# A change to a kernel

A Trainium2 kernel in raw Bass. Each change is traced through the code before it is run; then its result is given, and at the end why.

## The inputs

From the reference program:

~~~python
D_MODEL = 1024
BATCH = 1
SEQ = 256
DEPTH = 2
D_FF = 3 * D_MODEL
FFN_CONV = 3
N_BRANCH = 3
LRU_WIDTH = D_MODEL // 2
LRU_BLOCKS = 8
LRU_BLOCK_DIM = LRU_WIDTH // LRU_BLOCKS
LRU_CONV = 4
LRU_C = 8.0
DIFF_HEADS = 4
DIFF_HEAD_DIM = D_MODEL // 16
DIFF_WIDTH = DIFF_HEADS * 2 * DIFF_HEAD_DIM
ROT_DIM = DIFF_HEAD_DIM // 4
ROPE_THETA = 500000.0
Q_BLOCK = 128
RWKV_HEAD_DIM = 64
RWKV_WIDTH = D_MODEL // 2
RWKV_HEADS = RWKV_WIDTH // RWKV_HEAD_DIM
DECAY_LORA = 64
AAA_LORA = 64
GATE_LORA = 128
MV_LORA = 32
RWKV_COLS = 3 * RWKV_WIDTH + DECAY_LORA + AAA_LORA + GATE_LORA
NORM_EPS = 1e-6
SUBLN_EPS = 1e-5
GN_EPS = 64e-5
O_LX = N_BRANCH * D_MODEL
O_LY = O_LX + LRU_WIDTH
O_Q = O_LY + LRU_WIDTH
O_K = O_Q + DIFF_WIDTH
O_V = O_K + DIFF_WIDTH
O_RW = O_V + DIFF_WIDTH
IN_COLS = O_RW + RWKV_COLS
kernel_name = "hybrid_rglru_diffattn_rwkv7_adaln_block"
~~~

The reference program's inputs, by name, type and shape:

~~~text
x: float32 [1, 256, 1024]
c: float32 [1, 1024]
positions: int32 [1, 256]
w_mod: float32 [2, 1024, 6144]
b_mod: float32 [2, 6144]
norm1_g: float32 [2, 1024]
norm2_g: float32 [2, 1024]
final_g: float32 [1024]
w_in: float32 [2, 1024, 7424]
w_merge_a: float32 [2, 512, 1024]
w_merge_b: float32 [2, 512, 1024]
w_merge_c: float32 [2, 512, 1024]
w_out: float32 [2, 1024, 1024]
lru_conv_w: float32 [2, 4, 512]
lru_conv_b: float32 [2, 512]
lru_wa: float32 [2, 8, 64, 64]
lru_ba: float32 [2, 8, 64]
lru_wx: float32 [2, 8, 64, 64]
lru_bx: float32 [2, 8, 64]
lru_lambda: float32 [2, 512]
diff_lq1: float32 [2, 64]
diff_lk1: float32 [2, 64]
diff_lq2: float32 [2, 64]
diff_lk2: float32 [2, 64]
diff_subln_g: float32 [2, 128]
rwkv_mu: float32 [2, 1792]
rwkv_w0: float32 [2, 512]
rwkv_w2: float32 [2, 64, 512]
rwkv_a0: float32 [2, 512]
rwkv_a2: float32 [2, 64, 512]
rwkv_g2: float32 [2, 128, 512]
rwkv_kk: float32 [2, 512]
rwkv_ka: float32 [2, 512]
rwkv_rk: float32 [2, 8, 64]
rwkv_lnx_g: float32 [2, 512]
rwkv_lnx_b: float32 [2, 512]
rwkv_v0: float32 [1, 512]
rwkv_v1: float32 [1, 1024, 32]
rwkv_v2: float32 [1, 32, 512]
rwkv_vmu: float32 [1, 32]
ffn_up: float32 [2, 1024, 6144]
ffn_conv_w: float32 [2, 3, 6144]
ffn_conv_b: float32 [2, 6144]
ffn_down: float32 [2, 3072, 1024]
~~~

## The kernel

This version passes the check below. Parts that the changes do not touch are left out, as marked.

~~~python
import math
from contextlib import ExitStack
import numpy as np
import concourse.bass as bass
from concourse import mybir
ALU = mybir.AluOpType
ACT = mybir.ActivationFunctionType
F32 = mybir.dt.float32
F32R = mybir.dt.float32r
I32 = mybir.dt.int32
AX_X = mybir.AxisListType.X
P = 128
D = 1024
S = 256
L = 2
KT = D // P
W = 512
WT = W // P
# ... lines 19 to 21 left out
RW, LR, AT, GA, OU, UP, DN, PAIRS = 0, 7, 11, 17, 35, 39, 63, 75
GATES, MERGE = 12, GA + 12
MLP = PAIRS - UP
FIRST = 16
SLOTS = 4
PAIR = 2048
_NAMES = [("n1g", 8), ("n2g", 8), ("bmod", 48), ("mu", 14), ("w0", 4), ("a0", 4), ("v0", 4), ("ba", 4), ("bx", 4),
          ("kk", 4), ("ka", 4), ("rk", 4), ("lng", 4), ("lnb", 4), ("vmu", 1), ("sub", 1), ("cw", 16), ("cb", 4),
          ("lam", 4), ("fw", 144), ("fb", 48), ("fg", 8), ("cc", 8)]
COL, NP = {}, 0
for _n, _w in _NAMES:
    COL[_n] = NP
# ... lines 34 to 42 left out
WL, WG, WA, WX = 0, 512, 1024, 1536
# ... lines 44 to 65 left out
def row_of(g):
    l, k = divmod(g, PAIRS)
    if GA <= k < OU:
        kind, n, k0, _ = UNITS[max(u for u, unit in enumerate(UNITS) if unit[2] <= k)]
        return PAIRS * l + (GA + 2 * n + k - k0 if kind == "gate" else MERGE + n)
    return g
def banks_of(g):
# ... lines 73 to 78 stand in the diff
def _emptied():
    count, out = [0] * 4, []
    for g in range(L * PAIRS):
        out.append(list(count))
        if not DN <= g % PAIRS < PAIRS - 4:
            for b in banks_of(g):
                count[b] += 1
    return out
EMPTIED = _emptied()
def added(n):
# ... lines 89 to 101 stand in the diff
    steps = [("ak", 0, 0, 4), ("ak", 1, 0, 5), ("n", 0, 0, 6), ("n", 1, 0, 7), ("nt", 0, 0, 4), ("nt", 1, 0, 5)]
    other = 6
    for v in range(len(LEVELS)):
# ... lines 105 to 116 left out
def trunk_kernel(nc, wmain, wmod, small, v1v2, params, consts, lqk, x_t, positions, y_t):
    ctx = ExitStack()
    with ctx:
# ... lines 120 to 123 left out
        X = sb("X", [P, KT, S])
# ... lines 125 to 131 left out
        PR = sb("PR", [P, L, NP])
# ... lines 133 to 147 left out
        GG = sb("GG", [P, WT, S])
        BON = sb("BON", [P, WT, S])
# ... lines 150 to 153 left out
        YB = sb("YB", [P, WT, S])
# ... lines 155 to 178 left out
        RT = sb("RT", [P, S])
        CM = sb("CM", [P, NCOMP, CH])
        mod = sb("mod", [P, 12, KT])
        Acol = sb("Acol", [P, KT])
# ... lines 183 to 188 left out
        ps = ctx.enter_context(nc.psum_tensor("ps", [P, 8, 512], F32))
# ... lines 190 to 218 left out
        def col(l, name, i=0, n=1):
            return PR[:, l, COL[name] + i:COL[name] + i + n]
# ... lines 221 to 228 left out
        def chunk_of(buf, l, x):
# ... lines 230 to 232 left out
            at = slice(2 * P * j, 2 * P * j + 2 * P)
            if kind == "merge":
                return buf[:, s, :].rearrange("p (m c) -> p m c", m=4)[:, :, at]
            two = buf[:, s:s + 2, :] if s < 3 else buf[:, 0:4:3, :]
            return two.rearrange("p s (m c) -> p s m c", m=2)[:, :, :, at]
# ... lines 238 to 252 left out
        def every_other(ap, odd):
            if len(ap.shape) == 2:
# ... lines 255 to 261 stand in the diff
        s_m = [sem(f"mod_block_landed{i}") for i in range(2)]
        s_first = [sem(f"first_mod_blocks_landed{i}") for i in range(8)]
        s_pr, s_x = sem("parameters_landed"), sem("x_landed")
# ... lines 265 to 267 left out
        bank_free = [sem(f"bank_free{i}") for i in range(4)]
# ... lines 269 to 273 left out
        step = sem("dve_step")
        astep = sem("act_step")
        lora_z, lora_t, lora_mm, lora_act = sem("lora_shifted"), sem("lora_activated"), sem("lora_products"), sem("lora_read")
        zv_up, zv_ready, vf_moved, v_ready = sem("value_lora_up"), sem("value_lora_shifted"), sem("v_first_moved"), sem("v_ready")
        kk_raw, kk_sq, kk_mm, kk_rt = sem("kk_raw"), sem("kk_squared"), sem("kk_summed"), sem("kk_rooted")
        kk_used = sem("kk_root_used")
        rk_ready, bon_mm, bon_ready = sem("bonus_terms"), sem("bonus_summed"), sem("bonus_ready")
# ... lines 281 to 310 left out
        gg_ready, gn_kk = sem("norm_gains_gated"), sem("centred_gated")
        c_ready = sem("c_activated")
        x_tile, out_half = sem("residual_first_tile"), sem("out_first_tile")
# ... lines 314 to 320 left out
        n_step, n_astep = [0], [0]
        def tick(n):
            n[0] += 1
            return 1
        block = ctx.enter_context(nc.Block())
        @block.sync
        def _(sp):
            sp.dma_start(PR[:, :, :], params).then_inc(s_pr, 16)
            for g in range(8):
                sp.dma_start(first_blocks(g), wmod[2 * g:2 * g + 2].rearrange("n p d -> p n d")).then_inc(s_first[g], 16)
                if g == 1:
                    sp.dma_start(X[:, :, :], x_t).then_inc(s_x, 16)
# ... lines 333 to 337 left out
            def pair(g):
                if g >= PAIRS and g < PAIRS + SLOTS:
                    sp.wait_ge(lo_ready, 2 * (g - UP - SLOTS + 1))
# ... lines 341 to 343 left out
            for l in range(L):
# ... lines 345 to 352 left out
                for i in range(2):
                    for par in range(2):
                        at = WA + W * i
# ... lines 356 to 371 left out
                with sp.Fori(1, (PAIRS - UP) // 4) as i:
                    for q in range(4):
                        g0 = PAIRS * l + UP + q
# ... lines 375 to 381 left out
        def _(pool):
# ... lines 383 to 388 left out
            def mod_blocks(a, b):
                for n in range(a, b):
                    if n >= FIRST + 2:
# ... lines 392 to 394 left out
            for l in range(L):
                m0 = FIRST + 48 * l
                mod_blocks(m0 + 2 * l, m0 + 26)
                for n in range(4):
# ... lines 399 to 401 left out
                    pool.wait_ge(bank_free[b], EMPTIED[g][b] + 1)
# ... lines 403 to 411 left out
        def _(act):
# ... lines 413 to 415 left out
            A(sm[:, CSIL:CSIL + 8], PR[:, 0, COL["cc"]:COL["cc"] + 8], ACT.Tanh, scale=0.5).then_inc(pre_act, 1)
            def squares(n, a=0, b=KT):
# ... lines 418 to 421 left out
                for m in range(a, b):
                    if n and m % 2 == 0:
# ... lines 424 to 430 stand in the diff
                act.wait_ge(x_ss, n + 1)
                A(RT[:, :], ps[:, 4, 0:S], ACT.Ln, bias=sm[:, EPS6:EPS6 + 1], scale=1.0 / D).then_inc(astep, tick(n_astep))
                act.wait_ge(astep, n_astep[0])
                A(RT[:, :], RT[:, :], ACT.Exp, scale=-0.5).then_inc(x_rt, 1)
            def shifts(n, u):
                for m in range(KT):
# ... lines 437 to 439 left out
                    if n % 2:
                        if m == 0:
                            act.wait_ge(pair_done, PAIRS * (n // 2) + OU)
# ... lines 443 to 445 left out
            def evac(l, k, out, func=ACT.Identity, scale=1.0):
                g = PAIRS * l + k
                act.wait_ge(pair_done, g + 1)
                return A(out, duo(g % 4), func, scale=scale).then_inc(bank_free[g % 4], 1)
            for l in range(L):
                squares(2 * l)
                shifts(2 * l, 1 if l == 0 else 7)
                if l == 0:
# ... lines 454 to 459 left out
                    A(SIN[:, :], RT[:, :], ACT.Sin).then_inc(pre_act, 1)
# ... lines 461 to 470 left out
                for i, (dst, h) in enumerate(((LD, 0), (AB, 4))):
                    act.wait_ge(lora_mm, 3 * l + i + 1)
                    for j in range(4):
                        A(dst[:, j, :], duo(4 + 2 * i + j // 2)[:, j % 2, :], ACT.Tanh, scale=0.5,
                          bias=PH[:, l, h + j:h + j + 1]).then_inc(lora_act, 1)
# ... lines 476 to 478 left out
                for b in range(2):
                    A(GG[:, 2 * b:2 * b + 2, :], duo(4 + b), ACT.Copy).then_inc(lora_act, 1)
# ... lines 481 to 496 left out
                if l:
                    act.wait_ge(zv_up, 1)
                    A(RT[0:32, :], ps[0:32, 6, 0:S], ACT.Copy).then_inc(zv_up, 1)
                    act.wait_ge(zv_up, 3)
                    for j in range(4):
                        A(E[:, j, :], duo(6 + j // 2)[:, j % 2, :], ACT.Tanh, scale=0.5,
                          bias=PH[:, l, 8 + j:9 + j]).then_inc(zv_up, 1)
# ... lines 504 to 530 left out
                def gate_out(u):
# ... lines 532 to 536 left out
                    for t, b in enumerate(unit_banks(u)):
# ... lines 538 to 543 left out
                        i.then_inc(bank_free[b], 1)
# ... lines 545 to 554 left out
                for k in range(AT, AT + 6):
# ... lines 556 to 559 left out
                    A(R[:, 2 * (k - AT):2 * (k - AT) + 2, :], duo(g % 4), ACT.Identity).then_inc(bank_free[g % 4], 1)
# ... lines 561 to 629 left out
                A(YH[:, :, :], YB[:, :, :], ACT.Copy).then_inc(yh_ready, 1)
# ... lines 631 to 677 left out
                def high(i, n, early=False):
                    b = (g0 + n) % 4
                    act.wait_ge(s_w[b], i * 16 + 16 * ((g0 + n) // 4 + 1))
                    for h in range(2):
                        part = slice(h * D, h * D + D)
                        if early:
                            act.wait_ge(pair_done, PAIRS * l + OU)
# ... lines 685 to 695 left out
                def begin(i, q, first=False):
# ... lines 697 to 700 left out
                    for t in range(2):
                        j = i * 4 + (q + FT * t)
                        A(UB[:, q % 2, t, :], duo(b)[:, t, :], ACT.Identity, scale=PR[:, l, bass.ds(j + (COL["fw"] + 96), 1)],
                          bias=PR[:, l, bass.ds(j + COL["fb"], 1)]).then_inc(u_begun, 1)
# ... lines 705 to 732 left out
        def _(dve):
            V = nc.vector
            def after():
                dve.wait_ge(step, n_step[0])
# ... lines 737 to 744 left out
            def derived():
                dve.wait_ge(s_par, 64)
                for n in range(L):
                    V.tensor_scalar(PH[:, n, :], PR[:, n, COL["w0"]:COL["w0"] + 20], 0.5, None, ALU.mult).then_inc(step, tick(n_step))
# ... lines 749 to 759 left out
                for n, out in enumerate((red, YA[:, 1, :])):
                    after()
                    V.tensor_scalar(k1, ang, 1.0 / SQ2PI, 0.25 * n, ALU.mult, ALU.add).then_inc(step, tick(n_step))
                    after()
                    V.tensor_scalar(k1, k1, MAGIC, None, ALU.add).then_inc(step, tick(n_step))
                    after()
                    V.tensor_scalar(k1, k1, -MAGIC, None, ALU.add).then_inc(step, tick(n_step))
                    after()
                    V.scalar_tensor_tensor(out, k1, -C1, ang, ALU.mult, ALU.add).then_inc(step, tick(n_step))
                    after()
                    V.scalar_tensor_tensor(out, k1, -C2, out, ALU.mult, ALU.add).then_inc(step, tick(n_step))
                    after()
                    V.scalar_tensor_tensor(out, k1, -C3, out, ALU.mult, ALU.add).then_inc(step, tick(n_step))
                    after()
                    V.tensor_scalar(out, out, 0.5 * math.pi * n, PI_IN, ALU.add, ALU.min).then_inc(step, tick(n_step))
                    after()
                    V.tensor_scalar(out, out, -PI_IN, None, ALU.max).then_inc(pre_dve, 1)
                dve.wait_ge(pre_act, 4)
                for n in range(L):
                    lam = col(n, "lam", 0, 4)
                    V.tensor_tensor(sm[:, NLAM + n:NLAM + n + 1], sm[:, 25 + 2 * n:26 + 2 * n], sm[:, 24 + 2 * n:25 + 2 * n],
                                    ALU.subtract).then_inc(step, tick(n_step))
                    after()
                    V.tensor_scalar(sm[:, NLAM + n:NLAM + n + 1], sm[:, NLAM + n:NLAM + n + 1], -lambda_init(n), None,
                                    ALU.add).then_inc(step, tick(n_step))
                    V.tensor_scalar(sm[:, SUBG + n:SUBG + n + 1], col(n, "sub"), 1.0 - lambda_init(n), None, ALU.mult).then_inc(step, tick(n_step))
                    V.tensor_scalar(sm[:, N8 + 4 * n:N8 + 4 * n + 4], lam, -1.0, 0.0, ALU.mult, ALU.max).then_inc(step, tick(n_step))
                    after()
                    V.tensor_tensor(sm[:, N8 + 4 * n:N8 + 4 * n + 4], sm[:, N8 + 4 * n:N8 + 4 * n + 4], sm[:, 48 + 4 * n:52 + 4 * n],
                                    ALU.add).then_inc(step, tick(n_step))
                    after()
                    V.tensor_scalar(sm[:, N8 + 4 * n:N8 + 4 * n + 4], sm[:, N8 + 4 * n:N8 + 4 * n + 4], -4.0, None,
                                    ALU.mult).then_inc(step, tick(n_step))
                after()
                dve.wait_ge(pre_act, 6)
            def mod_block(n):
                u, kt = divmod(n, 8)
                if n < FIRST:
                    dve.wait_ge(s_first[n // 2], 16)
                    block = first_blocks(n // 2)[:, n % 2, :]
                else:
                    dve.wait_ge(s_m[n % 2], 16 * ((n - FIRST) // 2 + 1))
# ... lines 802 to 809 left out
                                           ALU.mult, ALU.add).then_inc(mod_used, 1)
            def mod_vector(u):
                dve.wait_ge(mod_mm, u + 1)
# ... lines 813 to 821 stand in the diff
                    mod_block(beside[0])
                    beside[0] += 1
            def norm_gain(gain, u):
                dve.wait_ge(mod_ready, u + 1)
                V.scalar_tensor_tensor(Acol[:, :], mod[:, u, :], 1.0, gain, ALU.add, ALU.mult).then_inc(step, tick(n_step))
            def norm(n, A_):
# ... lines 828 to 834 stand in the diff
                V.tensor_tensor(dst[:, :, 1:S], src[:, :, 0:S - 1], src[:, :, 1:S], ALU.subtract).then_inc(step, tick(n_step))
                V.tensor_scalar(dst[:, :, 0:1], src[:, :, 0:1], -1.0, None, ALU.mult).then_inc(step, tick(n_step))
                after()
                for j in range(n):
                    i = V.scalar_tensor_tensor(dst[:, j, :], dst[:, j, :], col(l, "mu", mu + j), src[:, j, :], ALU.mult, ALU.add)
# ... lines 840 to 843 left out
            for l in range(L):
                if l == 0:
                    norm_gain(col(l, "n1g", 0, 8), 0)
                norm(2 * l, Acol)
                if l == 0:
                    derived()
                dve.wait_ge(bank_free[(PAIRS * l) % 4], EMPTIED[PAIRS * l][(PAIRS * l) % 4] + 1)
                shift(G[:, 0:2, :], YA[:, 0:2, :], 2, l, 0, lora_z)
                mod_beside(2)
                for k in (1, 2):
                    g = PAIRS * l + k
                    dve.wait_ge(bank_free[g % 4], EMPTIED[g][g % 4] + 1)
                shift(G[:, 2:6, :], K_, 4, l, 2)
                after()
                for j in range(4):
                    V.tensor_scalar(KK[:, j, :], K_[:, j, :], col(l, "kk", j), None, ALU.mult).then_inc(kk_raw, 1)
                if l:
                    V.tensor_copy(VF, V_).then_inc(vf_moved, 1)
                mod_beside(2)
                dve.wait_ge(lora_act, 10 * l + 8)
                V.tensor_scalar(AB[:, :, :], AB[:, :, :], 0.5, 0.5, ALU.mult, ALU.add).then_inc(step, tick(n_step))
                V.tensor_scalar(LD, LD, -0.5 * EM05, -0.5 * EM05, ALU.mult, ALU.add).then_inc(step, tick(n_step))
                after()
                for j in range(4):
                    V.tensor_tensor_scan(CUM[:, j, :], C[:, RESET:RESET + S], LD[:, j, :], 0.0, ALU.mult, ALU.add).then_inc(step, tick(n_step))
                for k in (3, 4):
                    g = PAIRS * l + k
                    dve.wait_ge(bank_free[g % 4], EMPTIED[g][g % 4] + 1)
                shift(G[:, 6:10, :], R_, 4, l, 6)
                mod_beside(2)
                after()
# ... lines 875 to 877 left out
                after()
                V.tensor_tensor(cum4, cum4, along(mids, CH), ALU.subtract).then_inc(step, tick(n_step))
                after()
# ... lines 881 to 883 left out
                for j in range(4):
                    V.tensor_scalar(BON[:, j, :], AB[:, j, :], -1.0, col(l, "ka", j), ALU.add, ALU.mult).then_inc(step, tick(n_step))
                after()
                V.scalar_tensor_tensor(K_, BON[:, :, :], 1.0, K_, ALU.add, ALU.mult).then_inc(step, tick(n_step))
                after()
                mod_beside(2)
                def half_pairs_low(a, b):
                    for y in range(a, b):
                        s = (PAIRS * l + LR + y // 2) % 4
                        part = slice(y % 2 * D, y % 2 * D + D)
                        dve.wait_ge(ph_ready, 2 * (GA - LR) * l + y + 1)
                        V.tensor_tensor(RLO[:, s, part], ring[:, s, part], half_high(y).bitcast(F32), ALU.subtract).then_inc(pl_ready, 1)
                half_pairs_low(0, 2)
                dve.wait_ge(pair_done, PAIRS * l + LR)
                if l:
                    dve.wait_ge(zv_up, 1)
                for i, high in enumerate((HG0, HG1)):
                    dve.wait_ge(hg_ready, 2 * l + i + 1)
# ... lines 902 to 907 stand in the diff
                if l:
                    dve.wait_ge(vf_moved, 1)
                shift(G[:, 10:14, :], V_, 4, l, 10)
                after()
                for j in range(4):
# ... lines 913 to 925 stand in the diff
                    after()
                    V.tensor_tensor(E[:, :, :], E[:, :, :], VF, ALU.mult).then_inc(v_ready, 1)
                    dve.wait_ge(v_ready, 1)
                    V.tensor_tensor(V_, V_, E[:, :, :], ALU.add).then_inc(v_ready, 1)
                half_pairs_low(4, 6)
                mod_beside(2)
                half_pairs_low(6, 7)
# ... lines 933 to 935 left out
                half_pairs_low(7, 8)
                dve.wait_ge(kk_rt, 2 * (l + 1))
                V.tensor_tensor(KK[:, :, :], KK[:, :, :], E[:, :, :], ALU.mult).then_inc(kk_used, 1)
                V.tensor_tensor(LRA, CUM, LD, ALU.subtract).then_inc(cm_ready, 1)
                dve.wait_ge(kk_used, l + 1)
                V.tensor_tensor(AB[:, :, :], AB[:, :, :], KK[:, :, :], ALU.mult).then_inc(step, tick(n_step))
                half_pairs_low(8, 10)
# ... lines 943 to 945 left out
                for b in range(2):
                    V.tensor_tensor(BON[:, 2 * b:2 * b + 2, :], duo(6 + b), V_[:, 2 * b:2 * b + 2, :], ALU.mult).then_inc(bon_ready, 1)
                half_pairs_low(10, 12)
# ... lines 949 to 952 left out
                after()
# ... lines 954 to 956 left out
                half_pairs_low(12, 14)
                for k in (LR, LR + 1):
                    g = PAIRS * l + k
                    dve.wait_ge(bank_free[g % 4], EMPTIED[g][g % 4] + 1)
                for j in range(4):
                    V.tensor_scalar(XC[:, j, :], ZX[:, j, :], col(l, "cw", 12 + j), col(l, "cb", j), ALU.mult, ALU.add).then_inc(step, tick(n_step))
                for d in (1, 2, 3):
                    if d == 3:
                        half_pairs_low(14, 16)
                    after()
                    for j in range(4):
                        i = V.scalar_tensor_tensor(XC[:, j, d:S], ZX[:, j, 0:S - d], col(l, "cw", 4 * (3 - d) + j), XC[:, j, d:S],
# ... lines 969 to 973 left out
                for b in range(4):
                    g = PAIRS * l + AT + b
                    dve.wait_ge(bank_free[g % 4], EMPTIED[g][g % 4] + 1)
# ... lines 977 to 981 left out
                    V.tensor_tensor(tmp, duo(4 + b), over(SIN[:, :], 2), ALU.mult).then_inc(rope_mul, 1)
                    V.tensor_tensor(qk, qk, over(COS[:, :], 2), ALU.mult).then_inc(step, tick(n_step))
# ... lines 984 to 1000 stand in the diff
                    V.tensor_tensor(chunk_of(RLO, l, x), chunk_of(ring, l, x), chunk_high(x).bitcast(F32), ALU.subtract).then_inc(wl_ready, 1)
                def gated(p):
# ... lines 1003 to 1007 left out
                    for b in unit_banks(v):
                        dve.wait_ge(bank_free[b], EMPTIED[gv][b] + 1)
                    for t, b in enumerate(unit_banks(u)):
                        gate = gate_cols(min(p // 2, 1), t, half)
                        V.scalar_tensor_tensor(gate, gate, 1.0, ps[:, b, :], ALU.add, ALU.mult).then_inc(bank_free[b], 1)
                    if p >= 4:
                        for t, b in enumerate(unit_banks(u)):
                            acc = gate_cols(0, t, half)
                            dve.wait_ge(mg_ready, 4 * l + 2 * half + t + 1)
                            dve.wait_ge(bank_free[b], EMPTIED[g][b] + 1)
# ... lines 1018 to 1024 left out
                def branch_low(n, out, y, high):
                    dve.wait_ge(yh_ready, 4 * l + n + 1)
                    V.tensor_tensor(out, y, high.bitcast(F32), ALU.subtract).then_inc(yl_ready, 1)
                def read_scores(tt):
# ... lines 1029 to 1045 left out
                    after()
                    V.tensor_scalar(sm[:, MX:MX + 8], sm[:, MX:MX + 8], -0.125, None, ALU.mult).then_inc(mx_ready, 1)
                def weights(tt):
# ... lines 1049 to 1052 left out
                    after()
# ... lines 1054 to 1056 left out
                        V.tensor_scalar(sc[:, 0, h, :], sc[:, 0, h, :], sm[:, ls + h:ls + h + 1], None, ALU.mult).then_inc(step, tick(n_step))
                    after()
                    for h in range(4):
# ... lines 1060 to 1065 stand in the diff
                    dve.wait_ge(lr_act, 8 * l + j + 1)
                    V.tensor_scalar(LRA[:, j, :], LRA[:, j, :], 1.0, sm[:, N8 + 4 * l + j:N8 + 4 * l + j + 1], ALU.add, ALU.mult).then_inc(la_ready, 1)
                dve.wait_ge(lr_act, 8 * (l + 1))
# ... lines 1069 to 1072 left out
                after()
# ... lines 1074 to 1078 left out
                after()
                for j in range(4):
                    V.tensor_tensor_scan(ZX[:, j, :], E[:, j, :], LRI[:, j, :], 0.0, ALU.mult, ALU.add).then_inc(step, tick(n_step))
                after()
                for k in (LR + 2, LR + 3):
                    g = PAIRS * l + k
                    dve.wait_ge(bank_free[g % 4], EMPTIED[g][g % 4] + 1)
# ... lines 1086 to 1096 left out
                for n, b in enumerate((7, 4)):
                    dve.wait_ge(as_rt, 2 * l + n + 1)
                    e = E[:, 2 * n:2 * n + 2, :]
                    V.scalar_tensor_tensor(YB[:, 2 * n:2 * n + 2, :], duo(b), sm[:, SUBG + l:SUBG + l + 1], e,
                                           ALU.mult, ALU.mult).then_inc(yb_ready, 1)
                dve_chunks(16, 17)
                mod_vector(6 * l + 3)
                dve_chunks(17, 18)
                def blocks_of_two(at, src, mask, odd):
                    m = over(every_other(small_mask(mask), odd), 8)
                    return V.tensor_tensor(E[:, at, :].rearrange("p (j n) -> p j n", j=8), every_other(src, odd), m, ALU.mult)
# ... lines 1108 to 1110 left out
                for n, (kind, par, v, b) in enumerate(STEPS):
# ... lines 1112 to 1116 left out
                    elif kind == "nt":
                        blocks_of_two(par, oct(b), M_U1, 1).then_inc(t_ev, 1)
                        if par:
# ... lines 1120 to 1124 left out
                            for p2 in range(2):
                                for at, T_, odd in ((p2, TTm[:, p2], 1), (2 + p2, Tm[:, p2], 0)):
                                    if at >= 2:
                                        dve.wait_ge(step, n_step[0] - 1 + p2)
                                    V.tensor_tensor(every_other(T_, odd), every_other(T_, odd),
                                                    E[:, at, :].rearrange("p (j n) -> p j n", j=8), ALU.add).then_inc(t_init, 1)
                            dve_chunks(18, 19)
                    elif kind == "m":
                        V.tensor_tensor(Mm[:, par], oct(b), over(small_mask(LEVELS[v]), 8), ALU.mult).then_inc(t_ev, 1)
                        if par == 1 and v == 0:
                            branch_low(1, YBL[:, :, :], YB[:, :, :], YH[:, :, :])
                        elif par == 1 and v != 2:
                            dve_chunks((0, 20, 0, 23, 25)[v], (0, 21, 0, 24, 26)[v])
                    else:
                        T_ = (TTm if kind == "x" else Tm)[:, par]
                        V.tensor_tensor(T_, T_, oct(b), ALU.add).then_inc(t_ev, 1)
                        if par == 1 and v < 4:
                            if (kind, v) in (("x", 0), ("xt", 1), ("x", 2), ("xt", 3)):
                                dve_chunks((19, 21, 22, 24)[v], (20, 22, 23, 25)[v])
                            mod_beside(1)
# ... lines 1145 to 1149 left out
                for c in range(NCH):
# ... lines 1151 to 1154 left out
                    if c < NCH - 1:
# ... lines 1156 to 1159 left out
                        else:
                            dve.wait_ge(st_ready, 3 * l + c)
                            V.tensor_tensor(ST, ST, quad(5), ALU.add).then_inc(step, tick(n_step))
# ... lines 1163 to 1168 stand in the diff
                    V.scalar_tensor_tensor(o, duo(4 + b), -1.0 / 64, o, ALU.mult, ALU.add).then_inc(gn_c, 1)
                dve.wait_ge(gg_ready, 8 * (l + 1))
                for b in range(2):
                    dve.wait_ge(gn_c, 2 * l + b + 1)
                    V.tensor_tensor(KK[:, 2 * b:2 * b + 2, :], AB[:, 2 * b:2 * b + 2, :], GG[:, 2 * b:2 * b + 2, :], ALU.mult).then_inc(gn_kk, 1)
                dve_chunks(29, 32)
                for b in range(2):
# ... lines 1176 to 1180 left out
                    V.tensor_tensor(AB[:, 2 * b:2 * b + 2, :], k_, BON[:, 2 * b:2 * b + 2, :], ALU.add).then_inc(yc_ready, 1)
# ... lines 1182 to 1185 left out
                def out_low(j):
                    dve.wait_ge(oh_ready, 4 * l + j + 1)
                    b = (PAIRS * l + OU + j) % 4
                    V.tensor_tensor(RLO[:, b, :], ring[:, b, :], OWH[j].bitcast(F32), ALU.subtract).then_inc(ol_ready, 1)
                def merged_low(k):
                    dve.wait_ge(mh_ready, 4 * l + k + 1)
                    V.tensor_tensor(ML[:, 2 * k:2 * k + 2, :], duo(4 + k), MH[:, 2 * k:2 * k + 2, :].bitcast(F32),
                                    ALU.subtract).then_inc(ml_ready, 1)
                gated(4)
                mod_vector(6 * l + 4)
# ... lines 1196 to 1207 left out
                after()
                def residual(g, j, scale):
                    for i in range(2):
# ... lines 1211 to 1213 left out
                        elif g % PAIRS < UP:
                            dve.wait_ge(out_half, l + 1)
# ... lines 1216 to 1222 stand in the diff
                    for h in range(2):
                        part = slice(h * D, h * D + D)
                        dve.wait_ge(hi_ready, i * 8 + (2 * (MLP * l + n) + h + 1))
                        V.tensor_tensor(WLO[:, n % 2, part], ring[:, b, part], WH[:, n % 2, part].bitcast(F32),
                                        ALU.subtract).then_inc(lo_ready, 1)
                norm_gain(col(l, "n2g", 0, 8), 4 if l == 0 else 10)
                for j in range(4):
                    if j >= 2:
                        low(0, j - 2)
                    residual(PAIRS * l + OU + j, j, sm[:, FH:FH + 8])
                norm(2 * l + 1, Acol)
                u = 3 if l == 0 else 9
                for m in range(KT):
                    dve.wait_ge(hh_ready, KT * l + m + 1)
                    V.scalar_tensor_tensor(HL[:, m, :], H[:, m, :], mod[:, u, m:m + 1], HH[:, m, :].bitcast(F32),
                                           ALU.add, ALU.subtract).then_inc(hl_ready, 1)
                def conv_read(i, q):
                    if q < 0:
                        return i + EMPTIED[g0 + q + 4][(g0 + q) % 4]
                    return i + (EMPTIED[g0 + q][(g0 + q) % 4] + 1)
                def taps(i, q):
                    b = (g0 + q) % 4
                    for d in (1, 2):
                        for t in range(2):
                            j = i * 4 + (q + FT * t)
                            dve.wait_ge(u_begun if d == 1 else cv_step, i * 8 + (2 * (FT * l + q) + (2 if d == 1 else 1 + t)))
                            ins = V.scalar_tensor_tensor(UB[:, q % 2, t, d:S], duo(b)[:, t, 0:S - d],
                                                         PR[:, l, bass.ds(j + (COL["fw"] + 48 * (2 - d)), 1)], UB[:, q % 2, t, d:S],
                                                         ALU.mult, ALU.add)
                            ins.then_inc(cv_step if d == 1 else (cv_done, bank_free[b])[t], 1)
                def product(i, q):
                    dve.wait_ge(gl_done, i * 4 + (FT * l + q + 1))
                    dve.wait_ge(bank_free[(g0 + q) % 4], conv_read(i, q))
                    V.tensor_tensor(TP[:, q % 2, :], UB[:, q % 2, 0, :], UB[:, q % 2, 1, :], ALU.mult).then_inc(g_prod, 1)
                def hidden_low(i, q):
                    dve.wait_ge(gh_ready, i * 4 + (FT * l + q + 1))
                    V.tensor_tensor(GL[:, bass.ds(i * 4 + q, 1), :], TP[:, q % 2:q % 2 + 1, :],
                                    GH[:, bass.ds(i * 4 + q, 1), :].bitcast(F32), ALU.subtract).then_inc(g_ready, 1)
# ... lines 1261 to 1269 left out
                if l == 0:
                    for n in range(4, FT):
                        up_tile(n // 4, n % 4)
                        mod_beside(UP_BLOCKS[n])
# ... lines 1274 to 1295 left out
        def _(pe):
            MM = nc.tensor.matmul
            def mod_direct(n):
                u, kt = divmod(n, 8)
                pe.wait_ge(s_first[n // 2], 16)
                for j in range(KT):
                    MM(ps[:, 7 - u, j:j + 1], first_blocks(n // 2)[:, n % 2, j * P:(j + 1) * P], sm[:, CSIL + kt:CSIL + kt + 1],
                       start=(n % 8 == DIRECT[0] and j == 0), stop=False, skip_group_check=True)
            def mod_sum(u):
                pe.wait_ge(mod_used, added(8 * u + 7))
                if u > 1:
                    pe.wait_ge(mod_ready, u)
                for j in range(KT):
                    i = MM(ps[:, 6 if u == 1 else 7, j:j + 1], macc[:, u % 2, j * P:(j + 1) * P], sm[:, ONE1:ONE1 + 1],
                           start=(u > 1), stop=True, skip_group_check=True)
                i.then_inc(mod_mm, 1)
# ... lines 1312 to 1317 left out
            def keep_clock(n, b, moving):
                for _ in range(n):
                    MM(ps[:, b, 0:S], ones[:, :], moving, start=True, stop=True, skip_group_check=True)
            def landed(g):
                pe.wait_ge(s_w[g % 4], 16 * (g // 4 + 1))
            def emptied(g, b):
                if EMPTIED[g][b]:
                    pe.wait_ge(bank_free[b], EMPTIED[g][b])
            def w_of(g, m, k, n=KT):
                return ring[:, g % 4, (m * n + k) * P:(m * n + k + 1) * P]
            def passes(out, w_high, w_low, n, high, low, start, stop):
                at = slice(n * P, (n + 1) * P)
                MM(out, w_high[:, at], high, start=start, stop=False, skip_group_check=True)
                MM(out, w_high[:, at], low, start=False, stop=False, skip_group_check=True)
                return MM(out, w_low[:, at], high, start=False, stop=stop, skip_group_check=True)
            def product(l, k, rhs, wait_h=None):
                g = PAIRS * l + k
                landed(g)
                emptied(g, g % 4)
# ... lines 1337 to 1342 left out
            def product_split(l, k):
                g = PAIRS * l + k
                emptied(g, g % 4)
                y0 = 2 * (k - LR)
                for m in range(2):
                    pe.wait_ge(pl_ready, 2 * (GA - LR) * l + y0 + m + 1)
                    out, wh, wl = ps[:, g % 4, m * S:(m + 1) * S], half_high(y0 + m), RLO[:, g % 4, m * D:m * D + D]
                    for i in range(KT):
                        high, low = (HG0 if i < 4 else HG1)[:, i % 4, :], HGL[:, i, :]
                        if k == LR:
                            at = slice(i * P, (i + 1) * P)
                            pe.wait_ge(hg_ready, 2 * l + i // 4 + 1)
                            MM(out, wh[:, at], high, start=(m == 0 and i == 0), stop=False, skip_group_check=True)
                            MM(out, wl[:, at], high, start=False, stop=False, skip_group_check=True)
# ... lines 1357 to 1369 left out
            for l in range(L):
                if l == 0:
                    pe.wait_ge(c_ready, 1)
# ... lines 1373 to 1384 stand in the diff
                    product(l, k, H)
                pe.wait_ge(s_par, 64)
                pe.wait_ge(s_sw, 80 * (l + 1))
# ... lines 1388 to 1398 left out
                pe.wait_ge(lora_act, 10 * l + 4)
# ... lines 1400 to 1403 left out
                pe.wait_ge(lora_act, 10 * l + 8)
                mod_sum(6 * l + 2)
                if l:
                    pe.wait_ge(s_v12, 32)
                    pe.wait_ge(lora_act, 10 * l + 8)
                    for i in range(KT):
                        last = MM(ps[0:32, 6, 0:S], V1[:, i, :], H[:, i, :], start=(i == 0), stop=(i == KT - 1))
                    last.then_inc(zv_up, 1)
                    product_split(l, LR)
                    pe.wait_ge(zv_ready, 1)
                    pe.wait_ge(mod_ready, 9)
                    for j in range(4):
                        last = MM(duo(6 + j // 2)[:, j % 2, :], V2[0:32, j * P:(j + 1) * P], YB[0:32, 2, :], start=True, stop=True)
                    last.then_inc(zv_up, 1)
# ... lines 1418 to 1422 left out
                pe.wait_ge(lora_act, 10 * l + 10)
# ... lines 1424 to 1429 left out
                pe.wait_ge(lora_act, 10 * l + 8)
                if l:
                    pe.wait_ge(zv_up, 7)
# ... lines 1433 to 1436 left out
                for k in range(AT, GA):
                    product_split(l, k)
                    b = k - AT - 1
                    if 0 <= b < 4:
                        g = PAIRS * l + AT + b
                        pe.wait_ge(bank_free[g % 4], EMPTIED[g][g % 4] + 1)
                        if b < 2:
                            pe.wait_ge(kk_max, 2 * (l + 1))
                        else:
                            pe.wait_ge(bon_ready, 2 * (l + 1))
# ... lines 1447 to 1455 left out
                for t in range(2):
                    g = PAIRS * l + AT + 4 + t
                    pe.wait_ge(bank_free[g % 4], EMPTIED[g][g % 4] + 1)
# ... lines 1459 to 1465 left out
                def token_unit(u):
# ... lines 1467 to 1471 left out
                    for k in range(nk):
# ... lines 1473 to 1482 left out
                        at = slice(k % 2 * P, k % 2 * P + P)
# ... lines 1484 to 1635 left out
                def read_part(tt, m, tokm, first, done):
                    for j in range(4):
                        for par in range(2):
                            h = 2 * j + par
                            at = slice((4 * tt + j) * 64, (4 * tt + j + 1) * 64)
# ... lines 1641 to 1649 left out
                for c in range(NCH):
# ... lines 1651 to 1659 left out
                    if c:
# ... lines 1661 to 1667 left out
                        fill_some(FILL_CHAIN)
                        pe.wait_ge(u_ready, 3 * l + c)
                    if c < NCH - 1:
# ... lines 1671 to 1674 left out
                        fill_some(FILL_CHAIN)
                    if hf == 1:
                        read_part(tt, RBm, WY, False, o_mm)
                fill_some(FILL_OUT)
# ... lines 1679 to 1681 left out
                fill_some(FILL_NORM)
# ... lines 1683 to 1689 left out
                mod_sum(6 * l + 4)
# ... lines 1691 to 1697 left out
                                                       gate_cols(0, t, half)[:, m % 4 * P:m % 4 * P + P], mat(IDENT))
                        if m % 2:
                            last.then_inc(mt_mm, 1)
# ... lines 1701 to 1707 stand in the diff
                            pe.wait_ge(ml_ready, 4 * l + k // 2 + 1)
                            last = passes(residual_ps(g, j, m), OWH[j], RLO[:, g % 4, :], m * KT + k,
# ... lines 1710 to 1730 left out
                keep_clock(7, 6, C[:, 0:S])
                g0 = PAIRS * l + UP
                def up_first():
                    b = g0 % 4
                    pe.wait_ge(bank_free[b], EMPTIED[g0][b])
                    for m in range(2):
                        pe.wait_ge(lo_ready, 2 * MLP * l + m + 1)
                        for k in range(KT):
                            pe.wait_ge(hh_ready, KT * l + k + 1)
                            at = slice((m * KT + k) * P, (m * KT + k + 1) * P)
                            for w in (WH, WLO):
                                MM(ps[:, b, m * S:(m + 1) * S], w[:, 0, at], HH[:, k, :], start=(m == 0 and k == 0 and w is WH), stop=False,
                                   skip_group_check=True)
                    for m in range(2):
                        for k in range(KT):
                            pe.wait_ge(hl_ready, KT * l + k + 1)
                            at = slice((m * KT + k) * P, (m * KT + k + 1) * P)
                            last = MM(ps[:, b, m * S:(m + 1) * S], WH[:, 0, at], HL[:, k, :], start=False, stop=(k == KT - 1),
                                      skip_group_check=True)
                        last.then_inc((half_done, pair_done)[m], 1)
                def up(i, q):
                    g = g0 + q
                    b = g % 4
                    pe.wait_ge(bank_free[b], i + EMPTIED[g][b])
# ... lines 1755 to 1765 left out
                def down(i, q, first=False, tail=False):
                    g = PAIRS * l + DN + q
                    b = g % 4
                    if first:
                        emptied(g, b)
                    for m in range(2):
                        pe.wait_ge(lo_ready, i * 8 + (2 * (MLP * l + FT + q) + m + 1))
                        for k in range(KT):
                            if first and q == 0 and m == 0:
                                pe.wait_ge(g_ready, FT * l + k + 1)
                            at = k if first else bass.ds(i * 8 + k, 1)
                            last = passes(residual_ps(g, q, m), WH[:, q % 2, :], WLO[:, q % 2, :], m * KT + k, GH[:, at, :], GL[:, at, :],
# ... lines 1778 to 1781 left out
                for q in range(4):
                    down(0, q, True)
                    if q in DN_SUMS[l]:
                        mod_sum(DN_SUMS[l][q])
                pe.wait_ge(g_ready, FT * (l + 1))
# ... lines 1787 to 1792 stand in the diff
                            down(i, q)
                for q in range(4):
                    down(2, q, tail=True)
                    if 8 + q in DN_SUMS[l]:
                        mod_sum(DN_SUMS[l][8 + q])
                    if q >= 2:
                        ones_sum(2 * l + 2, (0, 6)[q - 2], (4, 8)[q - 2])
                if l == 0:
                    keep_clock(7, 6, C[:, 0:S])
def kernel(x, c, positions, w_mod, b_mod, norm1_g, norm2_g, final_g, w_in, w_merge_a, w_merge_b, w_merge_c, w_out,
# ... lines 1803 to 1816 left out
    for l in range(L):
# ... lines 1818 to 1838 left out
        vmu = np.concatenate([rwkv_vmu[l - 1], zero(P - 32, np.float32)]) if l else zero(P, np.float32)
        parts = {"n1g": norm1_g[l], "n2g": norm2_g[l], "bmod": bm, "mu": mu, "w0": rwkv_w0[l], "a0": rwkv_a0[l], "v0": v0,
                 "ba": lru_ba[l].reshape(-1), "bx": lru_bx[l].reshape(-1), "kk": rwkv_kk[l], "ka": rwkv_ka[l],
                 "rk": rwkv_rk[l].reshape(-1), "lng": rwkv_lnx_g[l], "lnb": rwkv_lnx_b[l], "vmu": vmu, "sub": diff_subln_g[l],
# ... lines 1843 to 1877 left out
~~~

## The check

Each version is built for the chip and then run in the instruction-level simulator with its race detector on. The run must end, and the outputs must be finite and agree with the reference within bounds. A version can fail by a data race, a semaphore race, a deadlock, NaN or inf, wrong values, a read of memory that it has not written, or a refusal by the build. The simulator fills memory that was never written with NaN and refuses most reads of bytes that still belong to an earlier tile. The race detector takes semaphore waits and drains, with what follows from them, as order. Queue order serves between TensorE's matmuls and transposes, except in the row-tile case below; on another engine it does not order a compute instruction's write after an earlier compute instruction's read, whatever the distance. It also counts as data races, when nothing orders them, two engines on one PSUM bank and 32-partition quadrant, reads included; two matmuls from different row tiles of one tiling mode into one bank and quadrant; and two Pool instructions in which different Q7 cores both read or both write the same 16 partitions, the cores being counted from each operand's start partition. A wait on an engine's compute instruction covers its earlier compute instructions. Most reads of SBUF or PSUM bytes last written under another tensor's name are refused, padding included.

## Change 1, to the kernel above

~~~diff
--- before.py
+++ after.py
@@ -73,6 +73,8 @@
     l, k = divmod(g, PAIRS)
     if GA <= k < OU:
         return [b for u, unit in enumerate(UNITS) if unit[2] == k for b in unit_banks(u)]
+    if OU <= k < UP:
+        return [k - OU]
     return [g % 4]
 def unit_banks(u):
     return [2 * (u % 2), 2 * (u % 2) + 1]
@@ -89,13 +91,13 @@
     return n + 1 - sum(d <= n for d in DIRECT)
 FILL = [8, 32, 48, 32, 36, 8, 20, 8] + [8] + [6, 8, 6] * 4 + [6, 6, 0]
 LEVEL0 = 9
-FILL_TURN, FILL_READ, FILL_CHAIN, FILL_OUT, FILL_NORM = 8, 8, 4, 6, 8
+FILL_TURN, FILL_READ, FILL_CHAIN, FILL_OUT, FILL_NORM = 8, 12, 4, 6, 8
 SCORES = [(0, 0, 0, 4), (0, 1, 0, 4), (1, 0, 0, 2), (1, 1, 0, 2), (1, 0, 2, 2), (1, 1, 2, 2)]
 SCORE_BANK = [6, 7, 4, 5, 6, 7]
-DIRECT = (3, 7, 11, 15)
+DIRECT = (3, 7, 11)
 UP_BLOCKS = [0] * 4 + [1, 0] * 10
-DN_BLOCKS = [[2, 2, 2, 2, 1, 1, 1, 1, 1, 1, 0, 0], [1, 1, 1, 1, 1, 1, 1, 1, 0, 0, 0, 0]]
-DN_SUMS = [{0: 5, 3: 6, 10: 7}, {8: 11}]
+DN_BLOCKS = [[2, 2, 2, 2, 2, 1, 1, 1, 1, 0, 0, 0], [1, 1, 1, 1, 1, 1, 1, 1, 0, 0, 0, 0]]
+DN_SUMS = [{2: 5, 4: 6, 9: 7}, {8: 11}]
 LOGARITHM = "natural_log"
 LEVELS = [M_U2, M_U4, M_U8, M_U16, M_U32]
 def solve_steps():
@@ -255,7 +257,7 @@
                 return ap.rearrange("p (n two) -> p n two", two=2)[:, :, odd]
             return ap.rearrange("p j (n two) -> p j n two", two=2)[:, :, :, odd]
         def residual_ps(g, j, i):
-            return ps[:, 5, 0:S] if (j, i) == (3, 1) else ps[:, g % 4, i * S:(i + 1) * S]
+            return ps[:, 5, 0:S] if (j, i) == (3, 1) else ps[:, banks_of(g)[0], i * S:(i + 1) * S]
         def duo(b):
             return ps[:, b, :].rearrange("p (t s) -> p t s", t=2)
         s_w = [sem(f"pair_landed{i}") for i in range(SLOTS)]
@@ -424,7 +426,8 @@
                         act.wait_ge(x_tile, 4 * (n - 1) + m // 2 + 1)
                     elif n:
                         g = PAIRS * ((n - 1) // 2) + (OU if n % 2 else PAIRS - 4) + m // 2
-                        act.wait_ge(bank_free[g % 4], EMPTIED[g][g % 4] + 1)
+                        b = banks_of(g)[0]
+                        act.wait_ge(bank_free[b], EMPTIED[g][b] + 1)
                     A(H[:, m, :], X[:, m, :], ACT.Square).then_inc(x_sq, 1)
                 if b < KT:
                     return
@@ -813,9 +816,10 @@
                 lay = 0 if u < 6 else 1
                 V.tensor_tensor(mod[:, u, :], ps[:, 6 if u == 1 else 7, 0:8], col(lay, "bmod", 8 * (u % 6), 8), ALU.add).then_inc(mod_ready, 1)
             for n in range(FIRST):
+                if n == FIRST - 2:
+                    mod_vector(0)
                 if n not in DIRECT:
                     mod_block(n)
-            mod_vector(0)
             beside = [FIRST]
             def mod_beside(n):
                 for _ in range(n):
@@ -828,7 +832,7 @@
                 after()
                 dve.wait_ge(x_rt, n + 1)
                 for m in range(KT):
-                    if (n, m) == (0, 4):
+                    if (n, m) == (0, 6):
                         mod_vector(1)
                     V.scalar_tensor_tensor(H[:, m, :], X[:, m, :], A_[:, m:m + 1], RT[:, :], ALU.mult, ALU.mult).then_inc(h_pre, 1)
             def shift(src, dst, n, l, mu, out=None):
@@ -902,6 +906,14 @@
                     V.tensor_tensor(HGL[:, 4 * i:4 * i + 4, :], H[:, 4 * i:4 * i + 4, :], high[:, :, :].bitcast(F32),
                                     ALU.subtract).then_inc(hgl_ready, 1)
                 half_pairs_low(2, 4)
+                if l:
+                    dve.wait_ge(zv_up, 2)
+                    zv = RT[0:32, :]
+                    V.tensor_tensor(YB[0:32, 2, 1:S], zv[:, 0:S - 1], zv[:, 1:S], ALU.subtract).then_inc(step, tick(n_step))
+                    V.tensor_scalar(YB[0:32, 2, 0:1], zv[:, 0:1], -1.0, None, ALU.mult).then_inc(step, tick(n_step))
+                    after()
+                    V.scalar_tensor_tensor(YB[0:32, 2, :], YB[0:32, 2, :], PR[0:32, l, COL["vmu"]:COL["vmu"] + 1], zv,
+                                           ALU.mult, ALU.add).then_inc(zv_ready, 1)
                 for k in (5, 6):
                     g = PAIRS * l + k
                     dve.wait_ge(bank_free[g % 4], EMPTIED[g][g % 4] + 1)
@@ -913,13 +925,6 @@
                     V.scalar_tensor_tensor(BON[:, j, :], R_[:, j, :], col(l, "rk", j), K_[:, j, :], ALU.mult, ALU.mult).then_inc(rk_ready, 1)
                 mod_vector(6 * l + 2)
                 if l:
-                    dve.wait_ge(zv_up, 2)
-                    zv, zd = RT[0:32, :], Acol
-                    V.tensor_tensor(YB[0:32, 2, 1:S], zv[:, 0:S - 1], zv[:, 1:S], ALU.subtract).then_inc(step, tick(n_step))
-                    V.tensor_scalar(YB[0:32, 2, 0:1], zv[:, 0:1], -1.0, None, ALU.mult).then_inc(step, tick(n_step))
-                    after()
-                    V.scalar_tensor_tensor(YB[0:32, 2, :], YB[0:32, 2, :], PR[0:32, l, COL["vmu"]:COL["vmu"] + 1], zv,
-                                           ALU.mult, ALU.add).then_inc(zv_ready, 1)
                     V.tensor_tensor(VF, VF, V_, ALU.subtract).then_inc(step, tick(n_step))
                     dve.wait_ge(zv_up, 7)
                     V.tensor_scalar(E[:, :, :], E[:, :, :], 0.5, 0.5, ALU.mult, ALU.add).then_inc(step, tick(n_step))
@@ -984,17 +989,9 @@
                     after()
                     dve.wait_ge(rope_mul, 4 * l + b + 1)
                     V.tensor_tensor(qk, qk, tmp, ALU.add).then_inc(qk_ready, 1)
-                    if b == 0:
-                        dve.wait_ge(lora_act, 10 * (l + 1))
-                        dve.wait_ge(bon_ready, 2 * (l + 1))
-                        for j in range(4):
-                            V.scalar_tensor_tensor(BON[:, j, :], BON[:, j, :], col(l, "lnb", j), GG[:, j, :], ALU.add, ALU.mult).then_inc(gg_ready, 1)
-                        dve.wait_ge(gg_ready, 8 * l + 4)
-                        for j in range(4):
-                            V.tensor_scalar(GG[:, j, :], GG[:, j, :], col(l, "lng", j), None, ALU.mult).then_inc(gg_ready, 1)
+                    if b < 2:
+                        half_pairs_low(16 + 2 * b, 18 + 2 * b)
                     if 0 < b < 3:
-                        half_pairs_low(14 + 2 * b, 16 + 2 * b)
-                    if b:
                         mod_beside(2)
                 def weights_low(x):
                     dve.wait_ge(wh_ready, NCHUNK * l + x + 1)
@@ -1060,6 +1057,7 @@
                         V.scalar_tensor_tensor(sc[:, 0, h, :], sc[:, 1, h, :], sm[:, ls + 4 + h:ls + 5 + h], sc[:, 0, h, :],
                                                ALU.mult, ALU.add).then_inc(p_ready, 1)
                 dve_chunks(0, 4)
+                mod_beside(2)
                 read_scores(0)
                 dve_chunks(4, 5)
                 for j in range(4):
@@ -1163,6 +1161,15 @@
                             after()
                             V.tensor_tensor(ST, ST, GM[c], ALU.mult).then_inc(st_ready, 1)
                         dve_chunks(26 + c, 27 + c)
+                    if c == 0:
+                        dve.wait_ge(lora_act, 10 * (l + 1))
+                        dve.wait_ge(bon_ready, 2 * (l + 1))
+                        for j in range(4):
+                            V.scalar_tensor_tensor(BON[:, j, :], BON[:, j, :], col(l, "lnb", j), GG[:, j, :], ALU.add, ALU.mult).then_inc(gg_ready, 1)
+                    if c == 1:
+                        dve.wait_ge(gg_ready, 8 * l + 4)
+                        for j in range(4):
+                            V.tensor_scalar(GG[:, j, :], GG[:, j, :], col(l, "lng", j), None, ALU.mult).then_inc(gg_ready, 1)
                 for b in range(2):
                     dve.wait_ge(gn_mm, 4 * l + 1 + b)
                     o = AB[:, 2 * b:2 * b + 2, :]
@@ -1216,7 +1223,7 @@
                         else:
                             dve.wait_ge(half_done, MLP * (l + 1))
                         V.scalar_tensor_tensor(X[:, m, :], residual_ps(g, j, i), scale[:, m:m + 1], X[:, m, :],
-                                               ALU.mult, ALU.add).then_inc((x_tile, bank_free[g % 4])[i], 1)
+                                               ALU.mult, ALU.add).then_inc((x_tile, bank_free[banks_of(g)[0]])[i], 1)
                 g0 = PAIRS * l + UP
                 def low(i, n):
                     b = (g0 + n) % 4
@@ -1373,12 +1380,10 @@
                     mod_direct(3)
                     ones_sum(0)
                     mod_direct(7)
-                    keep_clock(2, 5, X[:, 0, :])
+                    keep_clock(5, 5, X[:, 0, :])
                     mod_sum(0)
-                    keep_clock(2, 5, X[:, 0, :])
                     mod_direct(11)
-                    keep_clock(3, 5, X[:, 0, :])
-                    mod_direct(15)
+                    keep_clock(5, 5, X[:, 0, :])
                     mod_sum(1)
                 product(l, 0, H, wait_h=8 * l)
                 for k in range(1, 4):
@@ -1701,7 +1706,7 @@
                 def out(j, a, b):
                     g = PAIRS * l + OU + j
                     if a == 0:
-                        emptied(g, g % 4)
+                        emptied(g, j)
                     pe.wait_ge(ol_ready, 4 * l + j + 1)
                     for m in range(2):
                         for k in range(a, b):
@@ -1787,6 +1792,8 @@
                 if l == 0:
                     for q in range(4):
                         down(1, q)
+                        if 4 + q in DN_SUMS[l]:
+                            mod_sum(DN_SUMS[l][4 + q])
                 else:
                     with pe.Fori(1, 2) as i:
                         for q in range(4):
~~~

### Trace

1. Hunks in order.
- `banks_of`: out pairs (k 35 to 38) get PSUM bank `k - OU`; this feeds `EMPTIED`.
- Constants: `FILL_READ` 8 to 12; `DIRECT` loses 15; `DN_BLOCKS[0]` and `DN_SUMS[0]` are rearranged.
- `residual_ps`, `squares`, the residual's increment and `out`'s `emptied`: the same bank change, on `bank_free`.
- Prologue: `mod_vector(0)` before block 14; `mod_vector(1)` at m == 6.
- Value-LoRA shift (RT, YB, `zv_up`, `zv_ready`) moves before the V shift.
- The `gg_ready` block (BON, GG) moves from rope b == 0 to the chunk loop; `half_pairs_low(16..20)` moves one b earlier; one `mod_beside(2)` moves after `dve_chunks(0, 4)`.
- PE: `mod_direct(15)` removed, keep_clock counts changed, a `mod_sum` test added in `down(1, q)`.

2. Out banks. Layer 0 out pairs are g = 35 to 38, formerly banks 3, 0, 1, 2; layer 1 has g = 110 to 113, formerly 2, 3, 0, 1. Both now use 0, 1, 2, 3. Is any printed user left on `g % 4` for PSUM? PE writes through `residual_ps(g, j, m)`, DVE reads through the same function, the increment goes to `bank_free[banks_of(g)[0]]`, and `squares` waits on that same b. `out_low`'s `b = (PAIRS * l + OU + j) % 4` and `RLO[:, g % 4, :]` are SBUF ring slots, which did not move. Down pairs (k 63 and up) fall through to `g % 4`, so their increments stay.

3. Counts after the out pairs. `_emptied` uses `banks_of`, adding one to each of banks 0 to 3 for the four out pairs. The next pair, g0 = 39, uses bank 3, now last held by out j = 3. `up_first` waits `bank_free[b], EMPTIED[g0][b]`, so it starts after residual j = 3. Can that deadlock? `up_first` also needs `hh_ready`, which follows `norm(2 * l + 1)`, and DVE issues that after all four residuals. The residuals' own waits are for the out products, which PE issues before `up_first`; the `low` steps before j = 2 and 3 also wait `hi_ready` from ACT. For j = 3, i = 1 reads bank 5, and its increment on bank 3 follows the i = 0 read of bank 3 on the same engine. No cycle and no early reuse. `up(i, q)` adds i to a count from the same table, one per bank per trip, so layer 1's g0 = 114 in bank 2 is right too.

4. Out against the gate and merge units. `emptied(g, j)` waits for every earlier release of bank j. `unit_banks` alternates 0,1 and 2,3. With the old mapping, out j = 0 stood in bank 3 or 2; now it stands in 0. The interleaving at 1710 to 1730 is left out, but every unit that used bank j is counted in `EMPTIED[g][j]`, so no write lands in an occupied bank.

5. `DIRECT = (3, 7, 11)`. `added(7)` = 8 - 2 = 6, `added(14)` = 12, `added(15)` = 13. DVE's loop now runs block 15, making 13 increments, so `mod_sum(1)` can be met. Accumulation flags: `start=(n % 8 == DIRECT[0] and j == 0)` fires for 3 and for 11 (11 % 8 = 3), so banks 7 and 6 each get one start. `mod_sum(0)` and `mod_sum(1)` use start False and add to the columns written earlier. The one start in each bank clears its bits, as the Trainium skill's PSUM page describes; later columns find clear bits and overwrite. The sum over kt 0 to 7 is whole: 8 to 10 and 12 to 15 through macc, 11 directly. Block 15's bytes have a wait, `s_first[7]`. The location of `first_blocks` and its later writer are left out.

6. `mod_vector(0)` before block 14 waits `mod_mm` 1. PE needs `mod_used` 6 for it, and DVE has 11 by then (14 blocks less three). PE's earlier work is `mod_direct(3)`, `ones_sum(0)` and `mod_direct(7)`; the squares behind the second come from ACT. It reads bank 7 while `mod_direct(11)` may write bank 6, so no collision. `mod_vector(1)` at m == 6 needs `mod_used` 13, already reached. A later PE write to bank 7, `mod_sum(2)`, waits `mod_ready` 2.

7. Block totals in layer 0. From 16: four pairs of blocks give 24, the next 26, rope 4 plus the moved 2 give 32, the eight solve steps 40, `UP_BLOCKS` 10 more, 50. The new DN row gives 52, 54, 56, 58, 60, 61, 62, 63, 64 at index 8. `mod_sum(5)` needs 48: met. `mod_sum(6)` at index 4 needs 56: met at index 2. `mod_sum(7)` at 9 needs 64: met at 8. Index 4 is in `down(1, 0)`, which now tests `4 + q in DN_SUMS[l]`. Could block 56 overwrite macc[1] before `mod_sum(5)` reads it? It is issued at index 3, the sum at index 2; DVE's down loop, where `mod_vector(5)` would stand, is left out. Nothing printed shows a fault.

8. Value-LoRA shift. Does the early `zv_up` 2 hang? DVE already waited `zv_up` 1 before HGL, so PE's V1 product is past; only ACT's RT copy remains. ACT's `E` tanh stands straight after that copy. PE's `mod_sum(8)` before V1 needs 72 blocks; layer 1 has done its eight by then. Next, PSUM: V2 writes `duo(6 + j // 2)`, banks 6 and 7, while `mod_vector(8)` reads bank 7 and now follows `zv_ready`. The old order covered this with `zv_ready` alone; what covers it now is PE's `pe.wait_ge(mod_ready, 9)`, between `zv_ready` and V2. Nor does that wait cycle: `mod_vector(8)` follows only the V shift and the bonus terms.

9. The removed `after()` there: does `VF - V_` still see the V shift complete? `shift(G[:, 10:14, :], ...)` is followed by `after()` before the BON loop, and `vf_moved` is waited. E gets its tanh earlier, but DVE does not touch E between the new zv position and `zv_up` 7. YB[0:32, 2] is written by two steps, then `after()`, then the in-place op.

10. Rope. y = 16, 17 means k = 15, whose slot k = 11 used before. Does the earlier RLO write race `product_split(11)`? `half_pairs_low` waits `ph_ready`, ACT's high part of the newly landed ring data; the refill's own wait is left out, but its source ring is the slot `product_split(11)` reads. PE reaches `product_split(14)` with y up to 15, all supplied before rope, so PE does not wait on the moved halves until k = 15. At b == 1, y = 18 needs slot k = 12, and `product_split(12)` precedes rope product 0. ACT's order for these highs is left out.

11. Gains. `dve_chunks(26 + c, ...)` then 29 gives NCH = 4, so c == 0 and c == 1 both occur. BON reads GG and its own earlier value after `lora_act` 10(l+1) and `bon_ready`; GG is overwritten after `gg_ready` 8l + 4; the consumers wait `gg_ready, 8 * (l + 1)`. Both buffers stayed live to those consumers before. The dropped self-waits in rope are covered by that loop's `after()`.

12. keep_clock adds dummy matmuls; those in the diff go to bank 5 from landed X. `fill_some`, which takes `FILL_READ`, is left out.

13. Weighing: no printed line shows a fault; the residual doubts lie in left-out lines (DVE's down loop, ACT's high order). The riskiest new access is V2's write of bank 7 against `mod_vector(8)`'s read, closed by `pe.wait_ge(mod_ready, 9)`. The forecast is that the version passes.

Verdict before the run: it passes the check (chance of passing: 82 in 100).

### Result

The version deadlocked.

~~~text
DeadlockException: Deadlock detected!
simulate(): machine quiescent with 49 timeline(s) still parked — deadlock:
  core 0 I-1012: parked on SemWait { wait: SyncWait { sync_type: semaphore, id: 134, ant_name: Some("h_scaled"), wait_mode: sem_ge_imm, wait_value: Some(9), wait_reg: None }, receive_overhead_ns: 4 }
  core 0 I-12203: parked on SemWait { wait: SyncWait { sync_type: semaphore, id: 238, ant_name: Some("weights_low_ready"), wait_mode: sem_ge_reg, wait_value: None, wait_reg: Some("SP_tmp_205") }, receive_overhead_ns: 0 }
  core 0 I-2911: parked on SemWait { wait: SyncWait { sync_type: semaphore, id: 133, ant_name: Some("x_rooted"), wait_mode: sem_ge_imm, wait_value: Some(2), wait_reg: None }, receive_overhead_ns: 7 }
[cut]
~~~

## Trying a fix

The cut message shows a wait for x_rooted 2, which is norm(1) in layer 0, and one for h_scaled 9, that norm's first output. To reach norm(1), DVE has issued all four out residuals, so what is missing is the root from squares(1) and its sum. Between those points the change alters only the out pairs' banks. The line `return [k - OU]` moves pairs 35 to 38 from banks 3, 0, 1, 2 to 0, 1, 2, 3. For pair 36, `EMPTIED[36][0]` then already holds pair 35's release, so a wait on bank `g % 4` for one more asks for pair 40, which follows norm(1). Likely a left-out line still waits so; the printed users agree. A repair must give both one bank. Only the table is reachable, and `emptied(g, j)` must follow it.

~~~diff
--- before.py
+++ after.py
@@ -74,6 +74,4 @@
     if GA <= k < OU:
         return [b for u, unit in enumerate(UNITS) if unit[2] == k for b in unit_banks(u)]
-    if OU <= k < UP:
-        return [k - OU]
     return [g % 4]
 def unit_banks(u):
@@ -1707,5 +1705,5 @@
                     g = PAIRS * l + OU + j
                     if a == 0:
-                        emptied(g, j)
+                        emptied(g, banks_of(g)[0])
                     pe.wait_ge(ol_ready, 4 * l + j + 1)
                     for m in range(2):
~~~

The out products, their residual reads, the releases and the waits of `squares` all take the bank from `banks_of`, which again gives `g % 4`, as any left-out user would expect. Counts after pair 38 are those of the passing kernel. The moved gains, value shift, direct block and down sums stay. The risk is that the starving wait is another left-out one, or that the deadlock hid a fault in the down loop or layer 1. Chance of passing: 66 in 100.

The patched version deadlocked.

~~~text
DeadlockException: Deadlock detected!
simulate(): machine quiescent with 49 timeline(s) still parked — deadlock:
  core 0 I-1012: parked on SemWait { wait: SyncWait { sync_type: semaphore, id: 134, ant_name: Some("h_scaled"), wait_mode: sem_ge_imm, wait_value: Some(9), wait_reg: None }, receive_overhead_ns: 4 }
  core 0 I-12203: parked on SemWait { wait: SyncWait { sync_type: semaphore, id: 238, ant_name: Some("weights_low_ready"), wait_mode: sem_ge_reg, wait_value: None, wait_reg: Some("SP_tmp_205") }, receive_overhead_ns: 0 }
  core 0 I-2911: parked on SemWait { wait: SyncWait { sync_type: semaphore, id: 133, ant_name: Some("x_rooted"), wait_mode: sem_ge_imm, wait_value: Some(2), wait_reg: None }, receive_overhead_ns: 7 }
  core 0 I-2912: parked on DeviceAcquire { device: Engine { engine: DVE, component: WAIT_STAGE }, role: OTHER, parts: DeviceParts { mask: 65535, mode: 0 } }
[cut]
~~~

### A second try, on top of the first

The same three waits remain, so the first cause was wrong: the out banks were not the fault. The fault is a name. `squares(n, a=0, b=KT)` uses `b` as its end, and change 1's line `b = banks_of(g)[0]` overwrites it with a bank from 0 to 3. The range was already taken, so all eight squares are issued, but `if b < KT` is then true and the function returns before Ln and Exp. With n = 0 the line is never reached. With n = 1 ACT goes on to `shifts` and parks on h_scaled 9, while DVE in `norm(1)` parks on x_rooted 2, which only the skipped Exp gives. A repair must leave `b` alone, so the bank gets its own name. The out-bank branch, undone by the first try without need, is put back.

~~~diff
--- before.py
+++ after.py
@@ -74,4 +74,6 @@
     if GA <= k < OU:
         return [b for u, unit in enumerate(UNITS) if unit[2] == k for b in unit_banks(u)]
+    if OU <= k < UP:
+        return [k - OU]
     return [g % 4]
 def unit_banks(u):
@@ -425,6 +427,6 @@
                     elif n:
                         g = PAIRS * ((n - 1) // 2) + (OU if n % 2 else PAIRS - 4) + m // 2
-                        b = banks_of(g)[0]
-                        act.wait_ge(bank_free[b], EMPTIED[g][b] + 1)
+                        bank = banks_of(g)[0]
+                        act.wait_ge(bank_free[bank], EMPTIED[g][bank] + 1)
                     A(H[:, m, :], X[:, m, :], ACT.Square).then_inc(x_sq, 1)
                 if b < KT:
~~~

With `b` still KT, a full call reaches Ln and Exp, x_rooted becomes 2, and DVE can give h_scaled 9. The same holds for every later norm. The out banks again follow `k - OU` in the table, the products, the reads, the releases and the waits; `emptied` takes the bank from the same table. The risk is a left-out user of `g % 4`, or a fault in the down loop or layer 1 that the early return hid. Chance of passing: 88 in 100.

The patched version passed the check.

The run confirms the cause of the last try; the patched version was not run on a chip. The patch cures the fault, adds no order and gives up nothing, since the out banks are back. The first try guessed at a left-out line. It also said the change "alters only the out pairs' banks" there, but the change also binds `b` in `squares`. No other printed place needs mending.

## Why change 1 failed

The deciding rule is Python's rebinding of a parameter, and it comes from the code. Before the change the wait read `bank_free[g % 4]` in place and bound no name, so `b` kept its value up to the early return. The Ln and the Exp of `squares(1)` are absent from the program, so a chip would hang as well (not run there).

The trace in hindsight. Step 2 went wrong. It noted that `squares` "waits on that same b" and checked only the bank number, assuming `b` a fresh name. The printed `def squares(n, a=0, b=KT)` and the hunk's context line `if b < KT:` show the collision.

Step 3 then closed its deadlock question with "No cycle". It followed `up_first` to `hh_ready` and `norm(2 * l + 1)`, but not on to `dve.wait_ge(x_rt, n + 1)` and the ACT instruction that raises it. No cycle is needed here: the producer is never emitted. Step 13 therefore said wrongly that no printed line shows a fault, and ranked the wrong place as riskiest.

The first try repeated the slip of step 2: it followed the banks through the table and did not read `squares` to its end. The recounted numbers hold: 13 increments for `mod_sum(1)`, and the 56 blocks that `mod_sum(6)` (index 4) needs, reached at index 2.

To carry over. When a change assigns a local name inside a function that builds instructions, check that name against the parameters and every later use, such as an early return. Here a wait was parked because a rebound `b` kept the increment it needed from being emitted.
